# A change to a kernel

A Trainium2 kernel in raw Bass. Each change is traced through the code before it is run; then its result is given, and at the end why.

## The inputs

From the reference program:

~~~python
D_MODEL = 1024
BATCH = 1
SEQ = 1024
DEPTH = 1
DEC_BATCH = 1
DEC_SEQ = 64
PAST_LEN = 512
CHUNK = 64
EPS = 1e-6
BRANCH_W = D_MODEL // 2
GLA_HEADS = 4
GLA_DK = BRANCH_W // 8
GLA_DV = BRANCH_W // GLA_HEADS
GLA_LOWRANK = 16
GLA_TAU = 16.0
GDN_HEADS = 4
GDN_DK = BRANCH_W // GDN_HEADS
GDN_DV = BRANCH_W // GDN_HEADS
CONV_W = 4
S5_WIDTH = BRANCH_W
S5_GROUP = 16
S5_GROUPS = S5_WIDTH // S5_GROUP
S5_STATE = 64
GLA_QK = GLA_HEADS * GLA_DK
GLA_V = GLA_HEADS * GLA_DV
GDN_QK = GDN_HEADS * GDN_DK
GDN_V = GDN_HEADS * GDN_DV
GDN_CONV_CH = 2 * GDN_QK + GDN_V
IN_SIZES = (GLA_QK, GLA_QK, GLA_V, GLA_V, GLA_LOWRANK, GDN_CONV_CH, GDN_HEADS, GDN_HEADS, GDN_V, S5_WIDTH)
D_IN = 2 * GLA_QK + 2 * GLA_V + GLA_LOWRANK + GDN_CONV_CH + 2 * GDN_HEADS + GDN_V + S5_WIDTH
MOE_GROUPS = 4
EXPERTS_PER_GROUP = 4
N_EXPERTS = MOE_GROUPS * EXPERTS_PER_GROUP
TOP_K = 2
D_FF_EXPERT = D_MODEL // 4
kernel_name = 'hybrid_gla_gdn_s5_hmoe_streaming_step'
~~~

The reference program's inputs, by name, type and shape:

~~~text
x_prompt: float32 [1, 1024, 1024]
x_sample: float32 [1, 64, 1024]
c_prompt: float32 [1, 1024]
c_sample: float32 [1, 1024]
state_gla: float32 [1, 1, 4, 64, 128]
state_gdn: float32 [1, 1, 4, 128, 128]
cache_gdn_conv: float32 [1, 1, 3, 1536]
state_s5_re: float32 [1, 1, 32, 64]
state_s5_im: float32 [1, 1, 32, 64]
norm1_w: float32 [1, 1024]
norm2_w: float32 [1, 1024]
final_norm_w: float32 [1024]
w_ada: float32 [1, 1024, 6144]
b_ada: float32 [1, 6144]
w_in: float32 [1, 1024, 4120]
w_alpha_up: float32 [1, 16, 256]
b_alpha: float32 [1, 256]
gla_norm_w: float32 [1, 128]
conv_w: float32 [1, 4, 1536]
gdn_a_log: float32 [1, 4]
gdn_dt_bias: float32 [1, 4]
gdn_norm_w: float32 [1, 128]
s5_a_re: float32 [1, 32, 64]
s5_a_im: float32 [1, 32, 64]
s5_log_dt: float32 [1, 32]
s5_b_re: float32 [1, 32, 64, 16]
s5_b_im: float32 [1, 32, 64, 16]
s5_c_re: float32 [1, 32, 16, 64]
s5_c_im: float32 [1, 32, 16, 64]
s5_d: float32 [1, 512]
w_glu: float32 [1, 512, 512]
b_glu: float32 [1, 512]
w_br_a: float32 [1, 512, 1024]
w_br_b: float32 [1, 512, 1024]
w_br_c: float32 [1, 512, 1024]
w_gate: float32 [1, 1024, 3072]
b_gate: float32 [1, 3072]
w_out: float32 [1, 1024, 1024]
w_route_group: float32 [1, 1024, 4]
b_route_group: float32 [1, 4]
w_route_expert: float32 [1, 1024, 16]
b_route_expert: float32 [1, 16]
w_exp_gate: float32 [1, 16, 1024, 256]
w_exp_up: float32 [1, 16, 1024, 256]
w_exp_down: float32 [1, 16, 256, 1024]
~~~

## The kernel

This version passes the check below. Parts that the changes do not touch are left out, as marked.

~~~python
from contextlib import ExitStack
import numpy as np
import concourse.bass as bass
import concourse.mybir as mybir
F32 = mybir.dt.float32
I32 = mybir.dt.int32
U32 = mybir.dt.uint32
ALU = mybir.AluOpType
ACT = mybir.ActivationFunctionType
AX = mybir.AxisListType
P = 128
D = 1024
# ... lines 13 to 16 left out
NT = 9
TP = NT * P
# ... lines 19 to 22 left out
HEADS = 4
# ... lines 24 to 27 left out
CONVCH = 3 * BR
NCV = CONVCH // P
CW = 4
# ... lines 31 to 40 left out
FF = D // 4
# ... lines 42 to 54 left out
def stage_front(nc, g, d, out):
    with ExitStack() as ctx:
# ... lines 57 to 64 left out
        before = sb("before", [P, 2, PAIRS, NB + 2])
# ... lines 66 to 166 left out
        v_done = sem("v_done")
# ... lines 168 to 187 left out
        ps = [ctx.enter_context(nc.psum_tensor(f"fr_ps{b}", [P, 512], F32)) for b in range(8)]
# ... lines 189 to 271 left out
        def _(pool):
# ... lines 273 to 276 left out
            nc.gpsimd.memset(g.eps[:], EPS).then_inc(ident_made, 1)
# ... lines 278 to 314 left out
        def _(pe):
# ... lines 316 to 412 left out
            for p in range(PAIRS):
                if p >= 4:
                    pe.wait_ge(v_done, p - 3)
# ... lines 416 to 434 left out
            for q, (j, n) in enumerate(pieces):
                gate(j, n)
                if q == 0:
                    pe.wait_ge(v_done, PAIRS)
# ... lines 439 to 470 left out
        def _(act):
            act.wait_ge(cols_mod_done, 1)
            nc.scalar.activation(c_silu[:].rearrange("p k w -> p w k"), cols_mod[:, 4 * KD:6 * KD].rearrange("p (w k) -> p w k", w=2), ACT.Silu).then_inc(silu_done, 1)
            def square(i):
# ... lines 475 to 481 left out
                nc.scalar.activation(x_std[:, i:i + 1], x_ssq[:, i:i + 1], ACT.Sqrt, scale=1.0 / D, bias=g.eps[:]).then_inc(std_done, 1)
            def unload(i):
                act.wait_ge(x_turned, i + 1)
                nc.scalar.activation(g.h[:, 0:4, P * i:P * i + P], ps[2 * (i % 2)][:].rearrange("p (k t) -> p k t", k=4), ACT.Copy).then_inc(raw_low, 1)
# ... lines 486 to 499 left out
            for c in range(2):
                row, bank = MOD[c]
                nc.scalar.activation(mod_rows[:, c], ps[6 + bank][row:row + 2, :], ACT.Copy).then_inc(mod_low, 1)
# ... lines 503 to 505 left out
            for a, b, who in SCALED:
                for k in range(1, KD, 2):
                    nc.scalar.activation(g.h[:, k, a:b], g.h[:, k, a:b], ACT.Identity, scale=norm_scale[:, k, who:who + 1],
                                         bias=mod_cols[:, k, who:who + 1]).then_inc(odd_done, 1)
            for q in range(3 * KB):
                ct, (at, width) = q // 3, BLOCK_PIECES[q % 3]
                act.wait_ge(u_psum, q + 1)
                nc.scalar.activation(u_chan[:, ct, :, at // LB:(at + width) // LB], ps[6 + q % 2][:, 0:width].rearrange("p (b l) -> p l b", l=LB),
                                     ACT.Copy).then_inc(u_out, 1)
            act.wait_ge(nat_turned, 1)
            for q in range(8):
                act.wait_ge(b_turned, q + 1)
                r, p = q // 4, 4 * (q % 4)
                nc.scalar.activation(g.s5_b_cols[:, r, p:p + 4, :], ps[q % 4][:].rearrange("p (a s) -> p a s", a=4), ACT.Copy).then_inc(b_cols_done, 1)
            def gates(j):
                for n, (at, width) in enumerate(PIECES):
                    act.wait_ge(gate_psum, 3 * j + n + 1)
                    nc.scalar.activation(g.mix[:, j, at:at + width], ps[n][:, 0:width], ACT.Sigmoid, bias=b_gate[:, j:j + 1]).then_inc(gate_done, 1)
# ... lines 524 to 527 left out
            for p in range(PAIRS):
                act.wait_ge(v_psum, p + 1)
                nc.scalar.activation(before[:, :, p, 1:NB + 1], ps[4 + p % 4][:, 0:2 * NB].rearrange("p (r n) -> p r n", r=2), ACT.Copy).then_inc(v_done, 1)
# ... lines 531 to 540 left out
            for j in range(EARLY, KD):
                gates(j)
                if j == EARLY:
                    for c in range(8):
                        row, bank = MOD[c]
                        nc.scalar.activation(late_rows[row:row + 2, bank], ps[4 + bank][row:row + 2, :], ACT.Copy).then_inc(late_done, 1)
                    act.wait_ge(ends_turned, 1)
                    nc.scalar.activation(end_rows, ps[3][0:64, 0:P], ACT.Copy).then_inc(end_rows_done, 1)
        @block.vector
        def _(dve):
# ... lines 551 to 696 left out
            dve.wait_ge(v_done, PAIRS)
# ... lines 698 to 736 left out
def stage_glu(nc, g, d):
    with ExitStack() as ctx:
# ... lines 739 to 741 left out
        w, w_br, bias = g.glu_w, g.glu_w_br, g.glu_bias
        loaded, bias_loaded, br_loaded = g.glu_loaded, g.glu_bias_loaded, g.glu_br_loaded
        gate = sb("gate", [P, KB, 3 * NB])
        psum, gate_done, done, br_psum, mixed = (ctx.enter_context(nc.semaphore(f"glu_{n}")) for n in (
            "psum", "gate_done", "done", "br_psum", "mixed"))
        ps = [ctx.enter_context(nc.psum_tensor(f"glu_ps{b}", [P, 512], F32)) for b in range(8)]
# ... lines 748 to 788 left out
        def _(act):
            act.wait_ge(bias_loaded, 16)
            for n in range(3):
                at, width = piece(n)
                for j in range(KB):
# ... lines 794 to 796 left out
                    nc.scalar.activation(gate[:, j, 0:width], ps[j][:, 0:width], ACT.Sigmoid, bias=bias[:, j:j + 1]).then_inc(gate_done, 1)
# ... lines 798 to 897 left out
def pairs_scalar(nc, act, m, bias, group, r):
# ... lines 899 to 902 left out
    nc.scalar.activation(m.p1, m.bank["x"][:, 0:QW], ACT.Copy).then_inc(m.p1_done, 1)
    for name, tile, quarter in OUTPUTS:
# ... lines 905 to 913 left out
        nc.scalar.activation(to, src, ACT.Sigmoid, bias=bias[:, j:j + 1]).then_inc(m.sig, 1)
# ... lines 915 to 944 left out
def stage_gla(nc, g, d, out):
    with ExitStack() as ctx:
# ... lines 947 to 989 left out
        ps = [ctx.enter_context(nc.psum_tensor(f"gla_ps{b}", [P, 512], F32)) for b in range(8)]
# ... lines 991 to 1084 left out
        def _(act):
            def unload_in(q):
# ... lines 1087 to 1094 left out
                nc.scalar.activation(dst, src, ACT.Silu if kind == "v" and n else ACT.Copy).then_inc(in_done, 1)
# ... lines 1096 to 1099 left out
            for q, (j, n) in enumerate(PRE):
                at, width = PIECES[n]
                act.wait_ge(pre_psum, q + 1)
                nc.scalar.activation(pre[:, j, at:at + width], ps[4 + q % 4][:, 0:width], ACT.Identity,
                                     bias=b_alpha[:, j:j + 1]).then_inc(pre_done, 1)
# ... lines 1105 to 1111 left out
            nc.scalar.activation(expo, expo, ACT.Ln, bias=1.0).then_inc(soft, 1)
# ... lines 1113 to 1124 left out
            def unload_o(i):
                act.wait_ge(o_psum, i + 1)
                for half in range(2):
                    nc.scalar.activation(o_rows[:, i].rearrange("p (a h v) -> p h a v", a=2, h=2)[:, half], pair_of(ps[6 + half]),
                                         ACT.Copy).then_inc(o_done, 1)
# ... lines 1130 to 1135 left out
            for i in range(NT):
# ... lines 1137 to 1139 left out
                nc.scalar.activation(k_rows[:, i % 2], ps[i % 2][:, 0:2 * P], ACT.Copy).then_inc(k_rows_done, 1)
# ... lines 1141 to 1144 left out
            nc.scalar.activation(std[:], ssq[:], ACT.Sqrt, scale=1.0 / DV, bias=g.eps[:]).then_inc(std_done, 1)
            def merge_gates(j):
                for n, (at, width) in enumerate(PIECES):
# ... lines 1148 to 1150 left out
                    nc.scalar.activation(merge_gate[n][:, 0:width], gate_ps[n][:, 0:width], ACT.Sigmoid,
                                         bias=merge_bias[:, j:j + 1]).then_inc(merge_gate_done, 1)
            act.wait_ge(bias_loaded, 16)
            merge_gates(0)
            for i in range(NT):
                n = P if i < NT - 1 else DEC
                act.wait_ge(o_turned, i + 1)
                nc.scalar.activation(g.branch[:, :, P * i:P * i + n], ps[i % 4][:].rearrange("p (h t) -> p h t", h=HEADS)[:, :, 0:n],
                                     ACT.Copy, scale=norm_col[:, 0:1]).then_inc(branch_done, 1)
# ... lines 1160 to 1357 left out
def stage_gdn_in(nc, g, d, out):
    with ExitStack() as ctx:
# ... lines 1360 to 1366 left out
        NARROW = 4 * HEADS
        TRIO = 96
        w_ba = sb("w_ba", [P, KD, 32])
        pick = sb("pick", [P, 2 * HEADS, 32])
        fold = sb("fold", [TRIO, NARROW])
        narrow_cols = sb("narrow_cols", [TRIO, TP])
# ... lines 1373 to 1377 left out
        TAILS = 2 * (CW - 1) * NCV
        tails = sb("tails", [P, 2, CW - 1, NCV])
        tail_rows = g.tail_rows
        narrow = sb("narrow", [P, NT, NARROW])
        unit = sb("unit", [P, NT, 2 * HEADS])
# ... lines 1383 to 1385 left out
        ba_loaded, psum, raw_done, pads, edges, conv, silu_done, v_turned, v_done = (sem(n) for n in (
            "ba_loaded psum raw_done pads edges conv silu_done v_turned v_done").split())
        low_done = sem("low_done")
        loaded, w_loaded = g.taps_loaded, g.cv_loaded
        rate_loaded, masks, folds, sq_done, sq_psum, narrow_psum, narrow_out, narrow_turned, narrow_done = (sem(n) for n in (
            "rate_loaded masks folds sq_done sq_psum narrow_psum narrow_out narrow_turned narrow_done").split())
        root_done, unit_done, rate_done, beta_done, step, soft_done, scale_done, tails_done, tails_turned, tail_rows_done = (sem(n) for n in (
            "root_done unit_done rate_done beta_done step soft_done scale_done tails_done tails_turned tail_rows_done").split())
        ps = [ctx.enter_context(nc.psum_tensor(f"cv_ps{b}", [P, 512], F32)) for b in range(8)]
        narrow_ps = ps[5:8]
        block = ctx.enter_context(nc.Block())
        w_in = rows_view(d["w_in"][0])
        V0 = 2 * HEADS
        PAIRED = range(2, V0)
# ... lines 1400 to 1423 left out
        def _(sp):
# ... lines 1425 to 1429 left out
            sp.dma_start(w_ba[:, :, 2 * HEADS:NARROW], w_in[:, :, COL["beta"]:COL["beta"] + 2 * HEADS]).then_inc(ba_loaded, 16)
            sp.dma_start(rate[:], d["gdn_a_log"].broadcast_to([P, HEADS]), allow_slow_non_contiguous=True).then_inc(rate_loaded, 16)
            sp.dma_start(dt_bias[:], d["gdn_dt_bias"].broadcast_to([P, HEADS]), allow_slow_non_contiguous=True).then_inc(rate_loaded, 16)
# ... lines 1433 to 1438 left out
            for j in range(V0, NCV):
                if j < V0 + 2:
# ... lines 1441 to 1444 left out
            sp.wait_ge(tail_rows_done, 1)
            for who in range(2):
                sp.dma_start(out["conv"][who][0, 0].rearrange("t (k p) -> (t k) p", p=P),
                             tail_rows[TAILS // 2 * who:TAILS // 2 * who + TAILS // 2]).then_inc(g.conv_stored, 16)
        @block.gpsimd
        def _(pool):
            n = 0
            for t in (w_ba[:], raw[:, :, 0:CW - 1], v_cols[:, :, TOK:TP], g.gdn_qk[:, :, TOK:TP], narrow_cols[:, TOK:TP], pick[:]):
                if n:
                    pool.wait_ge(pads, n)
                nc.gpsimd.memset(t, 0.0).then_inc(pads, 1)
                n += 1
            pool.wait_ge(pads, n)
            for j in range(2 * HEADS):
                nc.gpsimd.memset(pick[:, j, j:j + 1], 1.0).then_inc(pads, 1)
                n += 1
                pool.wait_ge(pads, n)
            pool.wait_ge(loaded, 16 * (2 * CW - 1))
            def mask(m):
                blocks = g.gdn_blocks
                if m == 0:
                    nc.gpsimd.memset(blocks[:], 1.0).then_inc(masks, 1)
                elif m <= 4:
                    size = 4 << m
                    view = blocks[:, m - 1].rearrange("p (a b) -> p a b", b=size)
                    for q, (base, step_, cm) in enumerate(((0, -size, 1), (size - 1, size, -1))):
                        pool.wait_ge(masks, 2 * m - 1 + q)
                        nc.gpsimd.affine_select(out=view, in_=view, compare_op=ALU.is_ge, fill=0.0, base=base,
                                                pattern=[[step_, P // size], [0, size]], channel_multiplier=cm).then_inc(masks, 1)
                elif m <= 7:
                    q = 8 - m
                    pool.wait_ge(masks, 4 + m)
                    nc.gpsimd.tensor_tensor(blocks[:, q], blocks[:, q], blocks[:, q - 1], ALU.subtract).then_inc(masks, 1)
                elif m == 8:
                    nc.gpsimd.memset(g.gdn_state[:], 0.0)
                elif m == 9:
                    nc.gpsimd.memset(g.gdn_ssq[:], 1.0)
            for j in range(NCV):
                if j >= 3:
                    pool.wait_ge(conv, CW * (j - 2))
                    pool.wait_ge(tails_done, j - 2)
                if j:
                    pool.wait_ge(edges, j)
                nc.gpsimd.tensor_copy(raw[:, j % 3, SEQ + CW - 1:S0], history[:, j]).then_inc(edges, 1)
                mask(j)
                raw_complete(pool, j)
                src = raw[:, j % 3, SEQ:SEQ + CW - 1]
                pool.wait_ge(edges, j + 1)
                nc.gpsimd.tensor_copy(tails[:, 0, :, j], src)
                nc.gpsimd.tensor_copy(tails[:, 1, :, j], raw[:, j % 3, RAW - CW + 1:RAW]).then_inc(tails_done, 1)
        @block.tensor
        def _(pe):
            def turn_v(j):
                pe.wait_ge(silu_done, 2 * (j + 1))
                if j == V0:
                    pe.wait_ge(pads, 4)
                for q in range(3):
                    n = 3 * (j - V0) + q
                    if n >= 2:
                        pe.wait_ge(v_done, n - 1)
                    for a in range(3):
                        i = 3 * q + a
                        last = nc.tensor.transpose(ps[3 + n % 2][:, P * a:P * a + P], v_cols[:, j % 2, P * i:P * i + P], g.ident[:])
                    last.then_inc(v_turned, 1)
            def lengths(heads):
                pe.wait_ge(sq_done, heads[-1] + 1)
                if heads[0] == 0:
                    pe.wait_ge(pads, 6 + 2 * HEADS)
                for n, (at, width) in enumerate(PIECES):
                    for a, j in enumerate(heads):
                        last = nc.tensor.matmul(narrow_ps[n][32 * a:32 * a + 32, 0:width], pick[:, j], squares[:, j % 3, at:at + width],
                                                start=j < 3, stop=False, skip_group_check=True)
                last.then_inc(sq_psum, 1)
            def rates():
                pe.wait_ge(ba_loaded, 16)
                for n, (at, width) in enumerate(PIECES):
                    for k in range(KD):
                        a = k % 3
                        last = nc.tensor.matmul(narrow_ps[n][32 * a:32 * a + 32, 0:width], w_ba[:, k], g.h[:, k, at:at + width],
                                                start=False, stop=k >= KD - 3, skip_group_check=True)
                    last.then_inc(narrow_psum, 1)
# ... lines 1526 to 1534 stand in the diff
                pe.wait_ge(w_loaded[j % 2], 16 * (plain(j) // 2 + 1))
                for n, (at, width) in enumerate(PIECES):
                    if j == V0:
                        pe.wait_ge(*((low_done, 6), (m.sums, 26), (m.sums, 29))[n])
                    elif j:
                        pe.wait_ge(raw_done, 4 * (plain(j) - 1) + n + (2 if n == 2 else 1))
# ... lines 1541 to 1546 stand in the diff
                    pe.wait_ge(m.t_step, 4)
                if r == 0:
                    pe.wait_ge(m.raw_loaded[group % 2], 32 * ((group + 1) // 2))
                for name, a, b, start in PRODUCTS:
                    if r == 0 and a[0] == "s":
                        m.s_ready(pe, group, a)
                    if start:
                        if R:
                            pe.wait_ge(*dict(x=(low_done, R), z2=(m.sums, 5 * R), y=(m.sums, 5 * R - 4), z1=(m.sums, 5 * R - 1))[name])
                        elif name != "z2":
                            pe.wait_ge(raw_done, dict(x=5, y=6, z1=8)[name])
                    else:
                        pe.wait_ge(*dict(x=(m.p1_done, R + 1), z1=(m.sums, 5 * R + 2), z2=(m.sums, 5 * R + 3))[name])
                    for k in range(KH):
                        last = nc.tensor.matmul(m.bank[name][:, 0:QW], m.weights(group, a, k), m.moving(g, r, b, k), start=start and k == 0, stop=k == KH - 1,
                                                skip_group_check=True)
                    last.then_inc(m.prod, 1)
            product(0)
            product(1)
            for group in range(1, HEADS):
                for r in range(2):
                    pair_products(group, r)
                    if group == 2 and r == 0:
                        lengths((0, 1, 2))
            lengths((3, 4, 5))
            pe.wait_ge(m.sums, 30)
            for j in range(V0, NCV):
                product(j)
# ... lines 1575 to 1585 stand in the diff
            turn_v(NCV - 1)
        @block.scalar
        def _(act):
            def silu(j):
                act.wait_ge(conv, CW * (j + 1))
                dst = g.gdn_qk[:, j] if j < V0 else v_cols[:, j % 2]
                if j >= V0 + 2:
                    act.wait_ge(v_turned, 3 * (j - 1 - V0))
                nc.scalar.activation(dst[:, 0:SEQ], acc[:, 0:SEQ], ACT.Silu).then_inc(silu_done, 1)
                nc.scalar.activation(dst[:, SEQ:TOK], acc[:, SEQ + CW - 1:RUN], ACT.Silu).then_inc(silu_done, 1)
                if j < V0:
                    act.wait_ge(silu_done, 2 * (j + 1))
                    if j >= 3:
                        act.wait_ge(sq_psum, j // 3)
                    nc.scalar.activation(squares[:, j % 3], dst[:, 0:TOK], ACT.Square).then_inc(sq_done, 1)
            def free(j):
                if j >= 3:
                    act.wait_ge(conv, CW * (j - 2))
                    act.wait_ge(tails_done, j - 2)
            def copies(j):
                free(j)
                for n, (at, width) in enumerate(PIECES):
                    act.wait_ge(psum, 3 * plain(j) + n + 1)
                    end = min(at + width, SEQ)
                    nc.scalar.activation(raw[:, j % 3, CW - 1 + at:CW - 1 + end], ps[n][:, 0:end - at], ACT.Copy).then_inc(raw_done, 1)
                nc.scalar.activation(raw[:, j % 3, S0:RAW], ps[2][:, width - DEC:width], ACT.Copy).then_inc(raw_done, 1)
            def first(R):
                act.wait_ge(m.prod, 7 * R + 1)
                if R:
                    act.wait_ge(m.sums, 5 * R)
                nc.scalar.activation(m.p1, m.bank["x"][:, 0:QW], ACT.Copy).then_inc(m.p1_done, 1)
            def c11(group, r):
                R, j = 2 * (group - 1) + r, 2 * group
                free(j)
                act.wait_ge(m.prod, 7 * R + 5)
                for to, of in columns(2 * QW * r, QW):
                    nc.scalar.activation(raw[:, j % 3, to], m.bank["x"][:, of], ACT.Copy).then_inc(low_done, 1)
            copies(0)
            copies(1)
            silu(0)
            for group in range(1, HEADS):
                first(2 * group - 2)
                silu(2 * group - 2 if group > 1 else 1)
                c11(group, 0)
                first(2 * group - 1)
                if group > 1:
                    silu(2 * group - 1)
                c11(group, 1)
            silu(V0 - 2)
            copies(V0)
            silu(V0 - 1)
            for j in range(V0 + 1, NCV):
                copies(j)
                if j == 10:
# ... lines 1640 to 1653 stand in the diff
            act.wait_ge(soft_done, 1)
# ... lines 1655 to 1660 stand in the diff
                for q in range(3):
                    n = 3 * (j - V0) + q
                    dve.wait_ge(v_turned, n + 1)
                    h = j - V0
                    nc.vector.tensor_copy(g.gdn_v[:, 3 * q:3 * q + 3, DV * h:DV * h + DV],
                                          ps[3 + n % 2][:, 0:3 * P].rearrange("p (i v) -> p i v", i=3)).then_inc(v_done, 1)
            nc.vector.tensor_tensor(fold[:], g.ident[0:TRIO, 0:NARROW], g.ident[0:TRIO, 32:32 + NARROW], ALU.add).then_inc(folds, 1)
            dve.wait_ge(folds, 1)
            nc.vector.tensor_tensor(fold[:], fold[:], g.ident[0:TRIO, 64:64 + NARROW], ALU.add).then_inc(folds, 1)
            def convolve(j):
                raw_complete(dve, j)
                dve.wait_ge(edges, j + 1)
                dve.wait_ge(pads, 2)
                if j:
                    dve.wait_ge(silu_done, 2 * j)
                nc.vector.tensor_scalar(acc[:], raw[:, j % 3, 0:RUN], taps[:, j, 0:1], None, ALU.mult).then_inc(conv, 1)
                for t in range(1, CW):
                    dve.wait_ge(conv, CW * j + t)
                    nc.vector.scalar_tensor_tensor(acc[:], raw[:, j % 3, t:t + RUN], taps[:, j, t:t + 1], acc[:], ALU.mult, ALU.add).then_inc(conv, 1)
            def add(to, a, b, of_a=None):
                for at, of in to:
                    last = nc.vector.tensor_tensor(at, a[:, of] if of_a is None else at, b[:, of], ALU.add)
                last.then_inc(m.sums, 1)
            def pair_sums(group, r):
                R, j = 2 * (group - 1) + r, 2 * group
                bank = {n: b[:, 0:QW] for n, b in m.bank.items()}
                places = {(tile, quarter): [(raw[:, (j + tile) % 3, to], of) for to, of in columns(2 * QW * r + QW * quarter, QW)]
                          for tile in range(2) for quarter in range(2)}
                dve.wait_ge(m.p1_done, R + 1)
                dve.wait_ge(m.prod, 7 * R + 3)
                if R:
                    dve.wait_ge(m.sums, 5 * R)
                add([(m.p1, slice(0, QW))], m.p1, bank["y"])
                dve.wait_ge(m.sums, 5 * R + 1)
                dve.wait_ge(m.prod, 7 * R + 4)
                if j >= 2:
                    dve.wait_ge(conv, CW * (j - 1))
                    dve.wait_ge(tails_done, j - 1)
                add(places[1, 1], m.p1, bank["z1"])
                dve.wait_ge(m.sums, 5 * R + 2)
                add(places[1, 1], None, bank["z2"], "itself")
                yield
                dve.wait_ge(m.prod, 7 * R + 6)
                add(places[0, 1], m.p1, bank["z1"])
                if r and group < HEADS - 1:
                    pairs_sums_of_weights(nc, dve, m, group + 1)
                dve.wait_ge(m.prod, 7 * R + 7)
                add(places[1, 0], m.p1, bank["z2"])
                yield
            pairs_sums_of_h(nc, dve, g, m)
            pairs_sums_of_weights(nc, dve, m, 1)
            convolve(0)
            for group in range(1, HEADS):
                convolve(2 * group - 2 if group > 1 else 1)
                sums = pair_sums(group, 0)
                next(sums)
                if group > 1:
                    convolve(2 * group - 1)
                next(sums)
                sums = pair_sums(group, 1)
                next(sums)
# ... lines 1722 to 1735 stand in the diff
                                    ALU.add).then_inc(step, 1)
            dve.wait_ge(root_done, 1)
            nc.vector.reciprocal(unit[:], unit[:]).then_inc(unit_done, 1)
            dve.wait_ge(unit_done, 1)
            dve.wait_ge(beta_done, 1)
            nc.vector.tensor_scalar(g.gdn_q_unit[:], unit[:, :, 0:HEADS], DV ** -0.5, None, ALU.mult)
# ... lines 1742 to 1747 stand in the diff
            dve.wait_ge(rate_done, 1)
            nc.vector.scalar_tensor_tensor(g.gdn_log_g[:], g.gdn_log_g[:], -1.0, rate[:].unsqueeze(1).broadcast_to([P, NT, HEADS]),
                                           ALU.mult, ALU.mult)
def stage_gdn(nc, g, d, out):
    with ExitStack() as ctx:
        def sb(name, shape=(P, HEADS, P)):
            return ctx.enter_context(nc.sbuf_tensor("gd_" + name, list(shape), F32))
        def sem(name):
            return ctx.enter_context(nc.semaphore("gd_" + name))
        NG_ = NT * HEADS
        C = CHUNK
        def blocks_of(name, n):
            return sb(name, (P, n, HEADS, C))
        beta, v_scale, log_g = g.gdn_beta, g.gdn_v_scale, g.gdn_log_g
        grow = sb("grow", [P, 5, NT, HEADS])
        beta_grow = sb("beta_grow", [P, NT, HEADS])
        square = ctx.enter_context(nc.sbuf_tensor("gd_square", [P, P], mybir.dt.bfloat16))
        masks = sb("masks", (P, 2, C))
        one = sb("one", (P, C))
        sizes = sb("sizes", (P, 4, C))
        k_in = [sb(f"k_in{b}") for b in range(2)]
        k_out = [sb(f"k_out{b}") for b in range(2)]
        v_in = [sb(f"v_in{b}") for b in range(2)]
        wk = [sb(f"wk{b}") for b in range(2)]
        u, q_state = sb("u"), sb("q_state")
        state = [g.gdn_state, sb("state1")]
        steps = sb("steps", (P, HEADS, C))
        decays = blocks_of("decays", 2)
        a_mat = sb("a_mat", (P, HEADS, C))
        att = [sb(f"att{b}", (P, HEADS, C)) for b in range(3)]
        D_, X0, P2, XA, XB = (blocks_of(n, 2) for n in ("d", "x0", "p2", "xa", "xb"))
        between = blocks_of("between", 3)
        power4 = joint = sb("joint", (P, HEADS, C))
        solve_t = [sb(f"solve_t{b}", (P, HEADS, C)) for b in range(2)]
        w_gate = g.out_w
        JOBS = [(c, n) for c in range(KB) for n in range(3)]
        PLACES = 4
        SHARES = ((0, 3), (3, 6), (6, KD))
        names = ("pre_psum grow_done bg_done ssq compact steps dec_psum dec_exp dec_mask kq_psum a att at_psum dt x1t between d x1 "
                 "kt_psum k_in k_out v_in p2_psum p2 p4_psum p4 x2_psum x2 x3_psum x3 p16_psum p16 x4_psum x4 p32_psum p32 x5_psum x5 "
                 "p64_psum p64 x6_psum x6 gate_w0 gate_w1 gate_psum gate_out wk_psum wk u_psum u_out ds_psum state o_psum qs_out "
                 "o_out stored state_in").split()
        S = {n: sem(n) for n in names}
        ps = [ctx.enter_context(nc.psum_tensor(f"gd_ps{b}", [P, HEADS, P], F32)) for b in range(8)]
        gate_ps = ps[7][:].rearrange("p h t -> p (h t)")
        block = ctx.enter_context(nc.Block())
        q_all, k_all = g.gdn_qk[:, 0:HEADS], g.gdn_qk[:, HEADS:2 * HEADS]
        def pair(bank):
            return ps[bank][:].rearrange("p h t -> p (h t)").rearrange("p (r h t) -> p r h t", r=2, h=HEADS)
        def heads(mask):
            return mask.unsqueeze(1).broadcast_to([P, HEADS, C])
        def per_head(cols, n=P, width=P):
            return cols.unsqueeze(2).broadcast_to([n, HEADS, width])
        def tile(i):
            return slice(P * i, P * i + P)
        def chunk(i, c):
            return slice(P * i + C * c, P * i + C * c + C)
        def chunks_of(i):
            return (0, 1) if i < NT - 1 else (0,)
        def rows(c):
            return slice(C * c, C * c + C)
        @block.sync
        def _(sp):
            gate_view = rows_view(d["w_in"][0])[:, :, COL["gb"]:COL["gb"] + BR]
            def first_state():
                sp.wait_ge(S["state"], 16)
                sp.dma_start(out["gdn"][0][0, 0].rearrange("h k v -> k h v"), state[0][:]).then_inc(S["stored"], 16)
                sp.wait_ge(S["stored"], 16)
                sp.dma_start(state[0][:], d["state_gdn"][0, 0].rearrange("h k v -> k h v")).then_inc(S["state_in"], 16)
            for c in range(KB):
                if c >= 2:
                    sp.wait_ge(S["gate_psum"], 3 * (c - 1))
                sp.dma_start(w_gate[:, c % 2], gate_view[:, :, P * c:P * c + P]).then_inc(S[f"gate_w{c % 2}"], 16)
            merge_view = rows_view(d["w_gate"][0])
            for b in range(2):
                sp.wait_ge(S["gate_psum"], 3 * (b + 3))
                sp.dma_start(w_gate[:, b], merge_view[:, :, D + P * b:D + P * b + P]).then_inc(g.out_loaded[b], 16)
                if b == 0:
                    first_state()
            sp.wait_ge(S["state"], 17)
# ... lines 1828 to 1854 left out
        def _(act):
# ... lines 1856 to 1864 left out
            def keys_done(i):
                for c, bank in enumerate((2, 0)):
                    act.wait_ge(S["wk_psum"], 2 * i + c + 1)
                    nc.scalar.activation(wk[i % 2][:, :, rows(c)], pair(bank)[:, 0], ACT.Copy, scale=-1.0).then_inc(S["wk"], 1)
# ... lines 1869 to 1873 left out
            def copy(name, i, to, of):
                act.wait_ge(S[name + "_psum"], i + 1)
                nc.scalar.activation(to, of, ACT.Copy).then_inc(S[name], 1)
            def gates_out(i, q):
# ... lines 1878 to 1885 left out
                nc.scalar.activation(g.branch[:, c, at:at + width], gate_ps[:, 0:width], ACT.Copy).then_inc(S["gate_out"], 1)
# ... lines 1887 to 2184 left out
def stage_out_merge(nc, g, d):
    with ExitStack() as ctx:
# ... lines 2187 to 2197 left out
        bias = sb("merge_bias", [P, KD])
# ... lines 2199 to 2205 left out
        ps = [ctx.enter_context(nc.psum_tensor(f"go_ps{b}", [P, 512], F32)) for b in range(8)]
# ... lines 2207 to 2224 left out
        def _(sp):
# ... lines 2226 to 2229 left out
            sp.dma_start(bias[:], d["b_gate"][0].rearrange("(b k p) -> b p k", p=P, b=3)[1], allow_slow_non_contiguous=True).then_inc(bias_loaded, 16)
# ... lines 2231 to 2317 left out
        def _(act):
            def mix_gates(j):
                for n, (at, width) in enumerate(PIECES):
# ... lines 2321 to 2323 left out
                    nc.scalar.activation(mix_gate[n][:, 0:width], gate_ps[n][:, 0:width], ACT.Sigmoid, bias=bias[:, j:j + 1]).then_inc(mix_gate_done, 1)
            act.wait_ge(scaled, 2)
            nc.scalar.activation(std[:], ssq[:], ACT.Sqrt, scale=1.0 / DV, bias=g.eps[:]).then_inc(std_done, 1)
            for k in range(KB):
                nc.scalar.activation(g.branch[:, k], g.branch[:, k], ACT.Silu).then_inc(gate_done, 1)
# ... lines 2329 to 2332 left out
            for group in range(1, KD // 2):
                for r in range(2):
                    pairs_scalar(nc, act, m, bias, group, r)
# ... lines 2336 to 2390 left out
def stage_project(nc, g, d):
    with ExitStack() as ctx:
# ... lines 2393 to 2414 left out
        ps = [ctx.enter_context(nc.psum_tensor(f"pj_ps{b}", [P, 512], F32)) for b in range(8)]
# ... lines 2416 to 2650 left out
        def _(act):
            def unload(i):
                for c in range(2):
# ... lines 2654 to 2656 left out
                    nc.scalar.activation(h2t[:, i % 2, 4 * c:4 * c + 4], ps[4 + c][:].rearrange("p (k t) -> p k t", k=4), ACT.Copy).then_inc(S["h2t"], 1)
            def square(i):
# ... lines 2659 to 2664 left out
                nc.scalar.activation(std[:, i:i + 1], ssq[:, i:i + 1], ACT.Sqrt, scale=1.0 / D, bias=g.eps[:]).then_inc(S["std"], 1)
            square(0)
            square(1)
            for pair, (one, two) in enumerate(PAIR_TILES):
# ... lines 2669 to 2671 left out
                nc.scalar.activation(p1[:], bank["x"][:], ACT.Copy).then_inc(S["p1_done"], 1)
# ... lines 2673 to 2686 left out
        before, place, token, count, rank, reset, pick = g.not_before, g.place, g.token, g.count, g.rank, g.reset, g.pick
# ... lines 2688 to 2720 left out
        ps = [ctx.enter_context(nc.psum_tensor(f"rt_ps{b}", [P, 512], F32)) for b in range(6)]
# ... lines 2722 to 2853 left out
def stage_experts(nc, g, d, out):
    with ExitStack() as ctx:
# ... lines 2856 to 2863 left out
        silu = sb("silu", [P, FF])
# ... lines 2865 to 2867 left out
        S = {n: sem(n) for n in ("stored low_turned high_turned xt_out gate_psum up_psum silu inner inner_turned inner_t "
# ... lines 2869 to 2877 left out
        ps = [ctx.enter_context(nc.psum_tensor(f"ex_ps{b}", [P, 512], F32)) for b in range(8)]
# ... lines 2879 to 2972 left out
        def _(act):
            def unload(s):
# ... lines 2975 to 2977 left out
                nc.scalar.activation(xt[:, s % 2, 0:4], low_ps[:].rearrange("p (k t) -> p k t", k=4), ACT.Copy).then_inc(S["xt_out"], 1)
# ... lines 2979 to 2983 left out
            def copy_in(s, place):
                if s >= 2:
                    act.wait_ge(S["up_psum"], s - 1)
                nc.scalar.activation(lane_in[:, s % 2, 0:ACT_K].rearrange("p k g f -> p (k g f)"), g.ring[:, place, 0:2 * FF * ACT_K].rearrange("p r x -> p (r x)"),
                                     ACT.Copy).then_inc(S["in_copied_act"], 1)
            def copy_down(s, place):
                if s:
                    act.wait_ge(S["down_psum"], 2 * s)
                nc.scalar.activation(lane_down[:].rearrange("p k c -> p (k c)"), g.ring[:, place, 2 * KD * FF:2 * KD * FF + 2 * D].rearrange("p r x -> p (r x)"),
                                     ACT.Copy).then_inc(S["down_copied"], 1)
            act.preload_act_table(ACT.Silu)
# ... lines 2995 to 2997 left out
            for s in range(SLOTS):
# ... lines 2999 to 3005 left out
                nc.scalar.activation(silu[:], gate_ps[:, 0:FF], ACT.Silu).then_inc(S["silu"], 1)
                if s + 1 < SLOTS:
                    unload(s + 1)
            act.preload_act_table(ACT.Sqrt)
            for i in range(NT):
# ... lines 3011 to 3014 left out
                nc.scalar.activation(std[0:n, i:i + 1], ssq[0:n, i:i + 1], ACT.Sqrt, scale=1.0 / D, bias=g.eps[0:n]).then_inc(S["std"], 1)
        @block.vector
        def _(dve):
# ... lines 3018 to 3052 left out
            for s in range(SLOTS):
# ... lines 3054 to 3057 left out
                dve.wait_ge(S["silu"], s + 1)
# ... lines 3059 to 3061 left out
                nc.vector.scalar_tensor_tensor(inner[:], silu[:], g.row_w[:, s:s + 1], up_ps[:, 0:FF], ALU.mult, ALU.mult).then_inc(S["inner"], 1)
# ... lines 3063 to 3089 left out
def build(nc, d, out):
    g = Shared()
    out = dict(y=out[0:2], gla=(out[2], out[7]), gdn=(out[3], out[8]), conv=(out[4], out[9]), s5=(out[5:7], out[10:12]))
    with ExitStack() as ctx:
# ... lines 3094 to 3108 left out
        g.after = sb("after", [P, P])
        g.ones = sb("ones", [P, P])
        g.row_sel = sb("row_sel", [P, 2 * P])
        g.eps = sb("eps", [P, 1])
# ... lines 3113 to 3121 left out
        with ExitStack() as tables:
# ... lines 3123 to 3135 left out
            g.taps = right("taps", [P, NCV, CW], late)
            g.history = right("history", [P, NCV, CW - 1], late)
# ... lines 3138 to 3153 left out
        g.gdn_beta = sb("gdn_beta", [P, NT, HEADS], outer)
# ... lines 3155 to 3160 left out
        g.tail_rows = branch_flat[0:2 * (CW - 1) * NCV, 8 * BR:8 * BR + P]
# ... lines 3162 to 3221 left out
~~~

## The check

Each version is built for the chip and then run in the instruction-level simulator with its race detector on. The run must end, and the outputs must be finite and agree with the reference within bounds. A version can fail by a data race, a semaphore race, a deadlock, NaN or inf, wrong values, a read of memory that it has not written, or a refusal by the build. The simulator fills memory that was never written with NaN and refuses most reads of bytes that still belong to an earlier tile.

## Change 1, to the kernel above

~~~diff
--- before.py
+++ after.py
@@ -1526,9 +1526,8 @@
             def turn_narrow():
                 pe.wait_ge(narrow_out, 3)
                 pe.wait_ge(folds, 2)
-                pe.wait_ge(v_done, 3 * (NCV - 2 - V0))
                 for i in range(NT):
-                    last = nc.tensor.matmul(ps[4][:, NARROW * i:NARROW * i + NARROW], narrow_cols[:, P * i:P * i + P], fold[:],
+                    last = nc.tensor.matmul(narrow_ps[1][:, NARROW * i:NARROW * i + NARROW], narrow_cols[:, P * i:P * i + P], fold[:],
                                             start=i == 0, stop=i == NT - 1, skip_group_check=True)
                 last.then_inc(narrow_turned, 1)
             def product(j):
@@ -1541,6 +1540,8 @@
                     for k in range(KD):
                         last = nc.tensor.matmul(ps[n][:, 0:width], g.cv_w(j % 2)[:, k], g.h[:, k, at:at + width], start=k == 0, stop=k == KD - 1)
                     last.then_inc(psum, 1)
+                    if j == NCV - 1 and n == 0:
+                        turn_narrow()
             def pair_products(group, r):
                 R = 2 * (group - 1) + r
                 if R == 0:
@@ -1575,11 +1576,7 @@
                 if j == 9:
                     lengths((6, 7))
                     rates()
-                if j == NCV - 1:
-                    turn_narrow()
                 if j > V0:
-                    if j == NCV - 1:
-                        pe.wait_ge(narrow_done, 1)
                     turn_v(j - 1)
             pe.wait_ge(tails_done, NCV)
             nc.tensor.transpose(narrow_ps[0][0:TAILS, 0:P], tails[:].rearrange("p w t k -> p (w t k)"), g.ident[:]).then_inc(tails_turned, 1)
@@ -1640,14 +1637,14 @@
                     for n, (at, width) in enumerate(PIECES):
                         act.wait_ge(narrow_psum, n + 1)
                         nc.scalar.activation(narrow_cols[:, at:at + width], narrow_ps[n][0:TRIO, 0:width], ACT.Copy).then_inc(narrow_out, 1)
-                silu(j - 1)
-            silu(NCV - 1)
-            act.wait_ge(tails_turned, 1)
-            nc.scalar.activation(tail_rows, narrow_ps[0][0:TAILS, 0:P], ACT.Copy).then_inc(tail_rows_done, 1)
-            act.wait_ge(rate_loaded, 32)
-            act.wait_ge(narrow_done, 1)
-            nc.scalar.activation(unit[:], narrow[:, :, 0:2 * HEADS], ACT.Sqrt, bias=g.eps[:]).then_inc(root_done, 1)
-            nc.scalar.activation(g.gdn_beta[:], narrow[:, :, 2 * HEADS:3 * HEADS], ACT.Sigmoid).then_inc(beta_done, 1)
+                if j < NCV - 1:
+                    silu(j - 1)
+                if j == NCV - 2:
+                    silu(j)
+                    act.wait_ge(rate_loaded, 32)
+                    act.wait_ge(narrow_done, 1)
+                    nc.scalar.activation(unit[:], narrow[:, :, 0:2 * HEADS], ACT.Sqrt, bias=g.eps[:]).then_inc(root_done, 1)
+                    nc.scalar.activation(g.gdn_beta[:], narrow[:, :, 2 * HEADS:3 * HEADS], ACT.Sigmoid).then_inc(beta_done, 1)
             nc.scalar.activation(rate[:], rate[:], ACT.Exp).then_inc(rate_done, 1)
             act.wait_ge(step, 1)
             nc.scalar.activation(soft[:], g.gdn_log_g[:], ACT.Abs).then_inc(soft_done, 1)
@@ -1655,6 +1652,10 @@
             nc.scalar.activation(soft[:], soft[:], ACT.Exp, scale=-1.0).then_inc(soft_done, 1)
             act.wait_ge(soft_done, 2)
             nc.scalar.activation(soft[:], soft[:], ACT.Ln, bias=1.0).then_inc(soft_done, 1)
+            act.preload_act_table(ACT.Silu)
+            silu(NCV - 1)
+            act.wait_ge(tails_turned, 1)
+            nc.scalar.activation(tail_rows, narrow_ps[0][0:TAILS, 0:P], ACT.Copy).then_inc(tail_rows_done, 1)
         @block.vector
         def _(dve):
             def out_v(j):
@@ -1722,14 +1723,13 @@
                 next(sums)
             convolve(V0 - 2)
             convolve(V0 - 1)
-            for j in range(V0, NCV):
+            for j in range(V0, NCV - 1):
                 convolve(j)
-                if j == NCV - 1:
+                if j == NCV - 2:
                     dve.wait_ge(narrow_turned, 1)
-                    nc.vector.tensor_copy(narrow[:], ps[4][:, 0:NT * NARROW].rearrange("p (i c) -> p i c", i=NT)).then_inc(narrow_done, 1)
+                    nc.vector.tensor_copy(narrow[:], narrow_ps[1][:, 0:NT * NARROW].rearrange("p (i c) -> p i c", i=NT)).then_inc(narrow_done, 1)
                 if j > V0:
                     out_v(j - 1)
-            out_v(NCV - 1)
             dve.wait_ge(narrow_done, 1)
             dve.wait_ge(rate_loaded, 32)
             nc.vector.tensor_tensor(g.gdn_log_g[:], narrow[:, :, 3 * HEADS:], dt_bias[:].unsqueeze(1).broadcast_to([P, NT, HEADS]),
@@ -1742,6 +1742,9 @@
             nc.vector.tensor_tensor(g.gdn_v_scale[:], g.gdn_beta[:], unit[:, :, HEADS:], ALU.mult).then_inc(scale_done, 1)
             dve.wait_ge(scale_done, 1)
             nc.vector.tensor_tensor(g.gdn_beta[:], g.gdn_v_scale[:], unit[:, :, HEADS:], ALU.mult)
+            convolve(NCV - 1)
+            out_v(NCV - 2)
+            out_v(NCV - 1)
             dve.wait_ge(soft_done, 3)
             nc.vector.scalar_tensor_tensor(g.gdn_log_g[:], g.gdn_log_g[:], 0.0, soft[:], ALU.max, ALU.add).then_inc(step, 1)
             dve.wait_ge(step, 2)
~~~

### Trace

1. The hunks, in order.
- PE `turn_narrow`: drops `pe.wait_ge(v_done, 3 * (NCV - 2 - V0))`; its output moves from `ps[4]` to `narrow_ps[1]`, which is `ps[6]`, since `narrow_ps = ps[5:8]`.
- PE `product(j)`: calls `turn_narrow()` after piece 0 when `j == NCV - 1`.
- PE main loop: drops the old `turn_narrow()` call and the `narrow_done` wait before `turn_v(j - 1)`.
- ACT loop: at j = 10 it runs `silu(9)`, `silu(10)`, then waits `narrow_done` and does the Sqrt and Sigmoid. `silu(11)` and the `tail_rows` copy move behind the Ln, after a Silu table preload.
- DVE loop: stops at j = 10; the `narrow` copy happens at j = 10 and reads `ps[6]`.
- DVE tail: `convolve(11)`, `out_v(10)`, `out_v(11)` come after the last `g.gdn_beta` product.

2. Constants. CONVCH = 3 * 512 = 1536, so NCV = 12. HEADS = 4 gives V0 = 8. KD is 1024 / 128 = 8, NT = 9, and NARROW = 16. The V products are j = 8, 9, 10, 11.

3. Is `ps[6]` free and legal for the new output? NT * NARROW = 144 fp32 columns fit one 512-column bank. Before it, `rates()` accumulates in `ps[5]` to `ps[7]`, and ACT reads them in the three `narrow_out` copies. `turn_narrow` waits `narrow_out` for 3, so those reads have completed. Its first matmul has `start=i == 0`. The Trainium skill's PSUM page says this clears the written bits over the bank and the quadrants written. The output covers all 128 partitions, so the later eight matmuls find clear bits at their own columns and overwrite. DVE then reads under `narrow_turned`. The bank change closes on `pe.wait_ge(narrow_out, 3)`.

4. Can `turn_narrow` start before ACT reaches `copies(11)`? ACT at j = 10 does `copies(10)`, the three `narrow_out` copies, `silu(9)`, `silu(10)`, then stops at `act.wait_ge(narrow_done, 1)`. In `product(11)` piece 0 waits on `raw_done` of the previous plain product, which is `copies(10)`. That has been issued by then. So inside `product(11)` nothing asks for `copies(11)` before `turn_narrow`. This link is sound by itself. What remains is whether PE reaches `product(11)`.

5. PE order for the V part, from the loop: `product(8)`; `product(9)`, `lengths((6, 7))`, `rates()`, `turn_v(8)`; `product(10)`, `turn_v(9)`; `product(11)` with `turn_narrow` after its first piece; `turn_v(10)`; then `turn_v(11)`. PE therefore has to get through all the waits of `turn_v(9)` first.

6. The waits of `turn_v`, by hand. `n = 3 * (j - V0) + q`, and `if n >= 2: pe.wait_ge(v_done, n - 1)`.
- j = 8: n = 0, 1, 2; n = 2 waits v_done 1.
- j = 9: n = 3, 4, 5; the waits are v_done 2, 3, 4.
- j = 10: n = 6, 7, 8; the waits are 5, 6, 7.
So the last third of `turn_v(9)` needs four increments of `v_done`. These come one per `q` from `out_v`: `out_v(8)` supplies 1 to 3 and the first trip of `out_v(9)` supplies the fourth.

7. The DVE order in the new loop `for j in range(V0, NCV - 1)`:
- j = 8: `convolve(8)`.
- j = 9: `convolve(9)`, `out_v(8)`, so v_done reaches 3.
- j = 10: `convolve(10)`, then `dve.wait_ge(narrow_turned, 1)`, the copy of `narrow`, and only then `out_v(9)`.
The DVE queue is in order, so `out_v(9)` cannot pass the wait on `narrow_turned`.

8. Do these two close a cycle? PE is at `turn_v(9)`, q = 2, n = 5, waiting for v_done 4 with the count at 3. The fourth increment is behind DVE's wait for `narrow_turned`. The only increment of that is `last.then_inc(narrow_turned, 1)` in `turn_narrow`, called from `product(11)`, which is behind `turn_v(9)` on PE. The Trainium skill's TensorE page lets only weight loads run ahead; matmuls stay in program order, so PE does not step over it. The cycle is closed: PE waits for DVE and DVE waits for PE.

9. Is there another source of `v_done` in this stage? The semaphore is made in `stage_gdn_in`, and its only printed increment is in `out_v`. The calls to `out_v` are those of the loop and the two at the tail, all later than the wait. In the old order the DVE waited for `narrow_turned` at j = 11, after `out_v(9)` at j = 10 had taken the count to 6, which is also the number that the removed wait named. Moving the DVE copy one trip earlier, without moving `out_v(9)` before it, is what makes the cycle.

10. Is anything met before the standstill? `convolve(10)` waits `silu_done` 20, and `silu(9)` on ACT stands before the `narrow_done` wait. `silu(10)` needs `conv` 44 and `v_turned` 3, which `turn_v(8)` gives. ACT then stops at `narrow_done`, whose increment is on the DVE copy, so ACT joins the hang. None of these accesses has lost an ordering wait: the dropped `v_done` and `narrow_done` waits guard only the old use of `ps[4]`.

11. The remaining places, briefly. At the tail, ACT's `copies(11)` would precede the Exp, and DVE's `convolve(11)` needs those copies and `silu_done` 22, which `silu(10)` supplies. DVE would take `soft_done` 3 after `out_v(11)`, and ACT's Ln would come before `silu(11)`, so there is no second cycle. `tail_rows` reads `ps[5]` after `tails_turned`. These points never run.

12. Weighing. The bank move and the tail order look sound. The wait cycle between `turn_v(9)` and the DVE copy of `narrow` depends on no timing: v_done stops at 3 while 4 is needed on every schedule. The forecast is a deadlock in `stage_gdn_in`, with PE, DVE and ACT waiting on one another.

Verdict before the run: it deadlocks (chance of passing: 2 in 100).

### Result

The version deadlocked.

~~~text
DeadlockException: Deadlock detected!
simulate(): machine quiescent with 18 timeline(s) still parked — deadlock:
  Core 0: DVE waits for PE, PE waits for DVE.
  Core 0: DVE is stuck at I-5504 (TensorCopy, kernel.py:1730): cv_n
~~~

## Trying a fix

Step 8 found this cycle. The stuck TensorCopy at kernel.py:1730 is the DVE copy into `narrow`, held by `narrow_turned`; PE sits in `turn_v(9)`, needing v_done 4. The repair must place `out_v(9)` before that wait, keeping the copy at j = 10.

~~~diff
--- before.py
+++ after.py
@@ -1726,9 +1726,9 @@
             for j in range(V0, NCV - 1):
                 convolve(j)
+                if j > V0:
+                    out_v(j - 1)
                 if j == NCV - 2:
                     dve.wait_ge(narrow_turned, 1)
                     nc.vector.tensor_copy(narrow[:], narrow_ps[1][:, 0:NT * NARROW].rearrange("p (i c) -> p i c", i=NT)).then_inc(narrow_done, 1)
-                if j > V0:
-                    out_v(j - 1)
             dve.wait_ge(narrow_done, 1)
             dve.wait_ge(rate_loaded, 32)
~~~

`out_v(9)` takes v_done from 3 to 6, so PE finishes `turn_v(9)` and reaches `turn_narrow` inside `product(11)`. `turn_v(10)` needs 7, which the tail's `out_v(10)` supplies after `convolve(11)`; `silu(11)` then needs conv 48 and v_turned 6. No second cycle appears. The reordering removes no wait. The remaining risk is a fault in the change's tail or in left-out lines that the standstill hid. Chance of passing: 90 in 100.

The patched version passed the check.

The run confirms that taking `out_v(9)` before the wait ends the standstill; the patched version was not run on a chip. The patch cures the fault and gives up no part of the change; no run tested its other hunks alone. "The repair must place `out_v(9)` before that wait, keeping the copy at j = 10" asks too much: directly after the loop, the wait and copy would stand in the same DVE order. Nor must all of `out_v(9)` come before the wait: its first trip gives v_done 4, which is all that `turn_v(9)` still lacks.

## Why change 1 failed

The deciding rule comes from the code: each engine's stream meets its waits in order. The Trainium skill's PSUM page adds that the VectorE queue is strict FIFO. Before the change, the wait and the copy stood one trip later, behind `out_v(9)`, and that order protected them. A chip would hang too (not run).

The trace in hindsight. Steps 6 to 8 decided it, and the recount agrees with their numbers. Step 12 is false in "with PE, DVE and ACT waiting on one another": the cycle holds two engines. ACT waits for `narrow_done` from DVE, but neither stuck wait is for ACT. Step 9 is false in "all later than the wait": `out_v(8)`, called in the loop at j = 9, comes before it and gives the three increments that step 7 counts; only `out_v(9)`, `out_v(10)` and `out_v(11)` come later, so the step's conclusion stands.

Step 4 rested on `plain`, which is left out. The patched version keeps the move to `ps[6]`, the call inside `product(11)` and the late tail, so the check found no fault in what steps 3 and 11 judged; that settles nothing about the chip.

To carry over. When a consumer's wait is moved earlier on an in-order engine, list what now stands behind it there, and check that the producer's engine needs none of those increments, directly or through another engine, before it reaches the awaited instruction.
